# A change to a kernel

A Trainium2 kernel in Tile for eight cores. Each change is traced through the code before it is run; then its result is given, and at the end why.

## The inputs

From the reference program:

~~~python
D_MODEL = 1024
BATCH = 1
SEQ = 1024
DEPTH = 2
GRID_W = 64
CTX_LEN = 256
HEAD_DIM = 64
ROPE_THETA = 10000.0
EPS = 1e-6
Q_BLOCK = 128
NEG_INF = -1e30
ATTN_SCALE = HEAD_DIM ** -0.5
A_HEADS = 8
A_KV_HEADS = 2
B_HEADS = 8
B_KV_HEADS = 2
B_WINDOW = 128
C_WIDTH = 512
C_CONV = 31
D_HEADS = 8
NA_KH = 8
NA_KW = 16
A_Q = A_HEADS * HEAD_DIM
A_KV = A_KV_HEADS * HEAD_DIM
B_Q = B_HEADS * HEAD_DIM
B_KV = B_KV_HEADS * HEAD_DIM
D_W = D_HEADS * HEAD_DIM
EVEN_WIDTHS = (A_Q, A_KV, A_KV, A_Q, B_Q, B_KV, B_KV, B_Q)
ODD_WIDTHS = (C_WIDTH, C_WIDTH, C_WIDTH, D_W, D_W, D_W, D_W)
EVEN_IN = sum(EVEN_WIDTHS)
ODD_IN = sum(ODD_WIDTHS)
EVEN_MIX = A_Q + B_Q
ODD_MIX = C_WIDTH + D_W
kernel_name = "hybrid_dit_ctx_prefix_attn_conv_natten"
_drawn_inputs = setup_float32
def setup_float32(seed: int = 0) -> dict:
    key = jax.random.key(0)
    ks = jax.random.split(key, 24)
    n_even = (DEPTH + 1) // 2
    n_odd = DEPTH // 2
    f32 = jnp.float32
    def nrm(k, shape, scale):
        return jax.random.normal(k, shape, f32) * scale
    return {
        "x": nrm(ks[0], (BATCH, SEQ, D_MODEL), 1.0),
        "c": nrm(ks[1], (BATCH, D_MODEL), 1.0),
        "ctx": nrm(ks[2], (BATCH, CTX_LEN, D_MODEL), 1.0),
        "c_ctx": nrm(ks[3], (D_MODEL,), 1.0),
        "mod_w": nrm(ks[4], (DEPTH, D_MODEL, 3 * D_MODEL), 0.5 * D_MODEL ** -0.5),
        "mod_b": nrm(ks[5], (DEPTH, 3 * D_MODEL), 0.02),
        "norm_g": 1.0 + nrm(ks[6], (DEPTH, D_MODEL), 0.05),
        "ev_w_in": nrm(ks[7], (n_even, D_MODEL, EVEN_IN), D_MODEL ** -0.5),
        "ev_w_out": nrm(ks[8], (n_even, EVEN_MIX, D_MODEL), EVEN_MIX ** -0.5),
        "a_q_gain": 1.0 + nrm(ks[9], (n_even, HEAD_DIM), 0.05),
        "a_k_gain": 1.0 + nrm(ks[10], (n_even, HEAD_DIM), 0.05),
        "b_sink": nrm(ks[11], (n_even, B_HEADS), 0.5),
        "od_w_in": nrm(ks[12], (n_odd, D_MODEL, ODD_IN), D_MODEL ** -0.5),
        "od_w_out": nrm(ks[13], (n_odd, ODD_MIX, D_MODEL), ODD_MIX ** -0.5),
        "c_dw_w": nrm(ks[14], (n_odd, C_CONV, C_WIDTH), C_CONV ** -0.5),
        "c_dw_b": nrm(ks[15], (n_odd, C_WIDTH), 0.02),
        "c_ln_g": 1.0 + nrm(ks[16], (n_odd, C_WIDTH), 0.05),
        "c_ln_b": nrm(ks[17], (n_odd, C_WIDTH), 0.02),
        "d_rpb": nrm(ks[18], (n_odd, D_HEADS, 2 * NA_KH - 1, 2 * NA_KW - 1), 0.1),
        "final_g": 1.0 + nrm(ks[19], (D_MODEL,), 0.05),
    }
def setup_float32(seed=0):
    import zlib
    import numpy as np
    out = dict(_drawn_inputs(seed))
    spreads = {}
    factors = {'ctx': 3.721,
     'mod_b': 5.993,
     'norm_g': 7.612,
     'a_q_gain': 8.0,
     'a_k_gain': 8.0,
     'b_sink': 8.0,
     'c_dw_b': 38.571,
     'c_ln_g': 23.102,
     'c_ln_b': 59.881,
     'd_rpb': 21.711}
    for name, (base, spread) in spreads.items():
        noise = np.random.default_rng([zlib.crc32(name.encode()), seed]).standard_normal(out[name].shape)
        drawn = base * np.exp(spread * noise) if base else spread * noise
        out[name] = __import__('jax').numpy.asarray(drawn.astype(out[name].dtype))
    for name, factor in factors.items():
        out[name] = (out[name] * factor).astype(out[name].dtype)
    return out
def setup_inputs():
    return {k: jnp.asarray(v).astype(jnp.bfloat16) for k, v in setup_float32(0).items()}
~~~

## The kernel

This version passes the check below. Parts that the changes do not touch are left out, as marked.

~~~python
import numpy as np
import ml_dtypes
from concourse import mybir, bass
from concourse.libnrt import PhysicalAddress, logical_to_physical_core_id
from concourse.kernels.custom_comms.operand import get_peer_info
F = mybir.dt.float32
B = mybir.dt.bfloat16
H16 = mybir.dt.float16
R = mybir.dt.float32r
AL = mybir.AluOpType
AF = mybir.ActivationFunctionType
X = mybir.AxisListType.X
RG = [list(range(8))]
NEG = -1.0e30
SYNC_DEP = mybir.DependencyInfo(mybir.DependencyClass.Sync, mybir.DependencyReason.DATA)
SHARD = ("core_a", "core_b", "hbm")
BF = ml_dtypes.bfloat16
def input_shard_spec():
    return {
        "x": (None, SHARD, None),
        "ctx": (None, SHARD, None),
        "mod_w": (None, None, SHARD),
        "mod_b": (None, SHARD),
    }
def _mats():
    i = np.arange(128)
    ident = np.eye(128)
    perm = (i[:, None] == (i[None, :] ^ 1)).astype(np.float32)
    bones = ((i[:, None] // 64) == (i[None, :] // 64)).astype(np.float32)
    sels = [np.repeat(((i % 64) == j).astype(np.float32)[:, None], 128, 1) for j in range(4)]
    ones = np.ones((128, 128))
    return np.concatenate([ident, perm, bones, *sels, ones, ones / 512.0, ident[::-1]], 1).astype(np.float16)
# ... lines 33 to 48 left out
def _bmask():
    i = np.arange(128)
    m = np.zeros((8, 128, 6, 128), np.float32)
    left = np.where(i[None, :] < i[:, None], NEG, 0.0)
    right = np.where(i[None, :] > i[:, None], NEG, 0.0)
    for r in range(8):
        l_ = np.full((128, 128), NEG) if r == 0 else left
        r_ = np.full((128, 128), NEG) if r == 7 else right
        m[r, :, 0], m[r, :, 2], m[r, :, 4], m[r, :, 5] = l_, r_, l_.T, r_.T
    return m.astype(BF)
# ... lines 59 to 73 left out
def kernel(tc, ins, outs):
    from contextlib import ExitStack
    nc = tc.nc
    PE, V, S, G, SY = nc.tensor, nc.vector, nc.scalar, nc.gpsimd, nc.sync
    pid = nc.partition_id()
    b0 = (pid > 2) + (pid > 3) + (pid > 4)
    D = dict(
        mats=nc.inline_tensor(_mats(), name="cmats"),
        ident=nc.inline_tensor(np.eye(128).astype(BF), name="cident"),
# ... lines 83 to 85 left out
        pad=nc.dram_tensor("rpb_pad", [8, 22 * 64], B),
# ... lines 87 to 90 left out
        pw = st.enter_context(tc.sbuf_pool(name="pw", bufs=8))
        pwk = st.enter_context(tc.sbuf_pool(name="pwk", bufs=2))
        _body(tc, nc, ins, outs, D, pc, pw, pwk, pid, b0)
def _body(tc, nc, ins, outs, D, pc, pw, pwk, pid, b0):
    PE, V, S, G, SY = nc.tensor, nc.vector, nc.scalar, nc.gpsimd, nc.sync
    out = outs[0]
    H = (slice(0, 64), slice(64, 128))
    fifo = []
    def paced(o, i, depth=4, after=None):
        d = SY.dma_start(out=o, in_=i)
        if len(fifo) >= depth:
            tc.add_manual_dep(d.ins, fifo[-depth].ins.name, SYNC_DEP)
        if after is not None:
            tc.add_manual_dep(d.ins, after.ins.name, SYNC_DEP)
        fifo.append(d)
        return d
    def wload(t, src, step=2, after=None):
        for k in range(0, 8, step):
            paced(t[:, k:k + step], src[:, k:k + step], after=after)
    def wchunk(tag=None):
        if tag is None:
            return pw.tile([128, 8, 512], B, name="wch", tag="wch")
        return pc.tile([128, 8, 512], B, name="wch" + tag, tag=tag)
    ps = tc.psum_pool(name="ps", bufs=6)
    psA = ps.__enter__()
    def P1(shape=(128, 512), dt=F):
        return psA.tile(list(shape), dt, name="b", tag="b")
    r128 = lambda ap: ap.rearrange("(r f) -> r f", f=128)
    vecc = pc.tile([16, 128], B, name="vecc")
    vecb = pc.tile([24, 128], B, name="vecb")
    identb = pc.tile([128, 128], B, name="identb")
    mats = pc.tile([128, 10 * 128], H16, name="mats")
    xs = pc.tile([128, 1024], B, name="xs", tag="s_a")
    xc = pc.tile([32, 1024], B, name="xc", tag="s_b")
    rope = pc.tile([128, 2, 160], F, name="rope")
    modw = [pc.tile([128, 8, 384], B, name="modw0", tag="slotv2")]
    S.preload_act_table_set("exp_and_others")
    S.dma_start(out=vecc[0:8, :], in_=r128(ins["c"][0]))
    S.dma_start(out=vecc[8:16, :], in_=r128(ins["c_ctx"][:]))
# ... lines 130 to 132 left out
    S.dma_start(out=xc[:], in_=ins["ctx"][0])
    SY.dma_start(out=xs[:], in_=ins["x"][0])
    SY.dma_start(out=modw[0][:, 4:8], in_=mw[0][:, 4:8])
    S.dma_start(out=vecb[0:6, :], in_=ins["mod_b"].rearrange("l (r f) -> (l r) f", f=128))
    S.dma_start(out=vecb[6:22, :], in_=ins["norm_g"].rearrange("l (r f) -> (l r) f", f=128))
# ... lines 138 to 146 left out
    wqt = pc.tile([128, 2, 8, 512], B, name="wqt", tag="slotx")
# ... lines 148 to 151 left out
    sinkr = pc.tile([128, 8], B, name="sinkr")
    paced(sinkr[:], ins["b_sink"][0:1, :].broadcast_to([128, 8]))
    cw = pc.tile([31, 512], B, name="cw")
    paced(cw[:], ins["c_dw_w"][0])
    bmask = pc.tile([128, 6, 128], B, name="bmask")
    paced(bmask[:], D["bmask"][bass.ds(pid, 1)].rearrange("a p c n -> p (a c) n"))
    ident, perm, bones = mats[:, 0:128], mats[:, 128:256], mats[:, 256:384]
# ... lines 159 to 161 left out
    epst = pc.tile([128, 1], F, name="epst")
    V.memset(epst[:], 1e-6)
    mhalf = pc.tile([128, 1], F, name="mhalf")
    V.memset(mhalf[:], -0.5)
    st = pc.tile([128, 2], F, name="st")
    V.memset(st[:], 1024.0)
    onesf = pc.tile([128, 128], F, name="onesf")
    G.memset(onesf[:], 1.0)
    onesb = pc.tile([128, 128], B, name="onesb")
    V.memset(onesb[:], 1.0)
    mineK = pc.tile([128, 320], R, name="mineK")
    mineV = pc.tile([128, 324], H16, name="mineV")
    kvk = pc.tile([128, 10, 320], R, name="kvk", tag="slotk")
    zf = pc.tile([128, 320], F, name="zf")
    V.memset(zf[:], 0.0)
    V.memset(mineV[:, 0:260], 1.0)
    vctx = pc.tile([128, 2, 2, 130], H16, name="vctx")
    G.memset(vctx[:], 1.0)
    mp = {}
    for nm in "ABC":
        mp[nm] = pc.tile([128, 2, 64], B, name="mp" + nm)
        G.memset(mp[nm][:], 0.0)
    for e in (0, 9):
        V.tensor_copy(out=kvk[:, e, :], in_=zf[:])
    tp = P1([128, 16], B)
    PE.transpose(tp[:], vecc[:], identb[0:16, 0:16])
    cT = pc.tile([128, 16], F, name="cT")
    sc1 = pc.tile([128, 16], F, name="sc1")
    S.activation(out=cT[:], in_=tp[:], func=AF.Tanh, scale=0.5)
    scT = pc.tile([128, 8, 4], H16, name="scT")
    V.scalar_tensor_tensor(out=sc1[:], in0=cT[:], scalar=1.0, in1=tp[:], op0=AL.add, op1=AL.mult)
    scv = sc1[:].rearrange("p (c k) -> p k c", c=2)
    V.tensor_copy(out=scT[:, :, 0:2], in_=scv)
    V.tensor_tensor(out=scT[:, :, 2:4], in0=scv, in1=scT[:, :, 0:2], op=AL.subtract)
    xT = pc.tile([128, 8, 160], B, name="xT", tag="sh_xT")
    junk = pwk.tile([128, 8, 160], B, name="sq", tag="sq", bufs=1)
    jf = junk[:].rearrange("p a b -> p (a b)")
    S.activation(out=jf[:, 0:1024], in_=xs[:], func=AF.Square, accum_out=st[:, 0:1])
    S.activation(out=jf[0:32, 0:1024], in_=xc[:], func=AF.Square, accum_out=st[0:32, 1:2])
    def x_half(q):
        t = P1([128, 4, 160], B)
        for k in range(4):
            kk = q * 4 + k
            PE.transpose(t[:, k, 0:128], xs[:, kk * 128:(kk + 1) * 128], identb[:])
            PE.transpose(t[:, k, 128:160], xc[:, kk * 128:(kk + 1) * 128], identb[0:32, 0:32])
        (S.activation(out=xT[:, q * 4:q * 4 + 4, :], in_=t[:], func=AF.Copy) if q else V.tensor_copy(out=xT[:, q * 4:q * 4 + 4, :], in_=t[:]))
    def token_rows(dst, stv, cols):
        for i, (c0, np_) in enumerate(cols):
            dr = pwk.tile([128, 128], F, name="dr", tag="dr")
            V.tensor_scalar(out=dr[0:np_, 0:np_], in0=identb[0:np_, 0:np_], scalar1=stv[0:np_, i:i + 1], scalar2=None, op0=AL.mult)
            PE.matmul(dst[:, c0:c0 + np_], lhsT=onesf[0:np_, :], rhs=dr[0:np_, 0:np_], start=True, stop=True)
    pm = {}
    def mod_mm(l):
        pm[l] = P1([128, 3, 4])
        for j in range(3):
            for k in range(8):
                PE.matmul(pm[l][:, j, :], lhsT=modw[l][:, k, j * 128:(j + 1) * 128], rhs=scT[:, k, :],
                          start=(k == 0), stop=(k == 7))
# ... lines 220 to 222 left out
    vb = pc.tile([128, 24], F, name="vb")
    V.tensor_copy(out=vb[:], in_=tpb[:])
    mod_mm(0)
    V.tensor_scalar(out=st[:], in0=st[:], scalar1=1.0 / 1024, scalar2=1e-6, op0=AL.mult, op1=AL.add)
    G.tensor_tensor(out=st[:], in0=st[:], in1=mhalf[:].broadcast_to([128, 2]), op=AL.pow)
    mm, mg = [None, None], [None, None]
    def mod_fin(l):
        ml = pc.tile([128, 3, 2], F, name=f"ml{l}")
        mm[l] = pc.tile([128, 3, 2], F, name=f"mm{l}")
        mg[l] = pc.tile([128, 8, 6], F, name=f"mg{l}")
        V.scalar_tensor_tensor(out=ml[:], in0=pm[l][:, :, 0:2], scalar=0.5, in1=vb[:, 3 * l:3 * l + 3].unsqueeze(2).broadcast_to([128, 3, 2]),
                               op0=AL.mult, op1=AL.add)
        V.scalar_tensor_tensor(out=mm[l][:], in0=pm[l][:, :, 2:4], scalar=0.5, in1=ml[:], op0=AL.mult, op1=AL.add)
# ... lines 236 to 238 left out
    def modparts(l):
        m = mg[l][:].rearrange("p r (a c) -> p (r a) c", c=2)
        a = pc.tile([128, 8, 2], F, name=f"moda{l}")
        g = vb[:, 6 + 8 * l:14 + 8 * l].unsqueeze(2).broadcast_to([128, 8, 2])
        V.scalar_tensor_tensor(out=a[:], in0=m[:, 8:16, :], scalar=1.0, in1=g, op0=AL.add, op1=AL.mult)
        return a, m[:, 0:8, :], m[:, 16:24, :]
    def rsqrt_act(o, src, scale):
        S.activation(out=o, in_=src, func=AF.Ln, scale=scale, bias=epst[:, 0:1])
        S.activation(out=o, in_=o, func=AF.Exp, scale=-0.5)
    def xnorm(src, rs, n, gp=()):
        xn = pc.tile([128, 8, 160], F, name="xn" + n, tag="slotr" if n == "0" else "slotx")
        for q in range(4):
            (G if q in gp else V).tensor_tensor(out=xn[:, 2 * q:2 * q + 2, :], in0=src[:, 2 * q:2 * q + 2, :],
                                                in1=rs[:].unsqueeze(1).broadcast_to([128, 2, 160]), op=AL.mult)
        return xn
    def modulate(xn, a, b, eng):
        hT = pc.tile([128, 8, 160], H16, name="hT", tag="hT")
        G.tensor_tensor(out=xn[:, :, 128:160], in0=xn[:, :, 128:160], in1=a[:, :, 1].unsqueeze(2).broadcast_to([128, 8, 32]), op=AL.mult)
        for k in range(8):
            if eng[k] == "S":
                S.activation(out=hT[:, k, 0:128], in_=xn[:, k, 0:128], func=AF.Identity, scale=a[:, k, 0:1], bias=b[:, k, 0:1])
            else:
                e = V if eng[k] == "V" else G
                e.tensor_scalar(out=hT[:, k, 0:128], in0=xn[:, k, 0:128], scalar1=a[:, k, 0:1], scalar2=b[:, k, 0:1],
                                op0=AL.mult, op1=AL.add)
        V.tensor_tensor(out=hT[:, :, 128:160], in0=xn[:, :, 128:160], in1=b[:, :, 1].unsqueeze(2).broadcast_to([128, 8, 32]), op=AL.add)
        return hT
    def warm(n, rhs):
        p = P1()
        for _ in range(n):
            PE.matmul(p[:], lhsT=onesb[:], rhs=rhs, start=True, stop=True)
    with tc.collective(replica_groups=RG, shared_outs=[mg[0][:]], sems=1) as cc:
        n = cc.remote_dma_broadcast_einops(mg[0][:], mm[0][:].rearrange("p a b -> p (a b)"), remote_sem=cc.sems[0],
# ... lines 272 to 274 left out
        warm(9, mats[:, 0:512])
        xn0 = xnorm(xT[:], rsb, "0")
        cc.wait_inc(cc.sems[0], n, acquire=[mg[0][:]])
    permr = pc.tile([128, 128], R, name="permr")
    bonesr = pc.tile([128, 128], R, name="bonesr")
    V.tensor_copy(out=permr[:], in_=perm)
    V.tensor_copy(out=bonesr[:], in_=bones)
    qgain = pc.tile([128, 1], F, name="qgain")
    V.tensor_scalar(out=qgain[:], in0=vb[:, 22:23], scalar1=0.125, scalar2=None, op0=AL.mult)
    kgain = vb[:, 23:24]
    a0, sh0, gate0 = modparts(0)
    hT = modulate(xn0, a0, sh0, "VSGVSVSG")
    kvv = pc.tile([128, 10, 324], H16, name="kvv", tag="slotv2")
    for e in (0, 9):
        V.memset(kvv[:, e, :], 0.0)
    fl = lambda t: t.rearrange("p a b -> p (a b)")
    def rope_pre(raw, n, normed, gain):
        xg = pwk.tile([128, 2, 160], R, name="xg", tag="xg")
        S.activation(out=xg[:, 0:n], in_=raw, func=AF.Identity, scale=gain)
        s_ = None
        if normed:
            s_ = pwk.tile([128, 2, 160], R, name="sqh", tag="sqh", bufs=2)
            S.activation(out=s_[:, 0:n], in_=raw, func=AF.Square)
        t1 = pwk.tile([128, 2, 160], F, name="t1", tag="t1", bufs=3)
        if n == 2:
            G.tensor_tensor(out=t1[:], in0=xg[:], in1=rope[:, 0, :].unsqueeze(1).broadcast_to([128, n, 160]), op=AL.mult)
        else:
            V.scalar_tensor_tensor(out=t1[:, 0:n], in0=raw, scalar=gain, in1=rope[:, 0, :].unsqueeze(1).broadcast_to([128, n, 160]),
                                   op0=AL.mult, op1=AL.mult)
        return xg, t1, s_, n
    def rope_post(pre, dst, addeng):
# ... lines 306 to 308 left out
        sw = P1([128, 512])
        PE.matmul(sw[:, 0:w], lhsT=permr[:], rhs=fl(xg[:, 0:n]), start=True, stop=True)
        if s_ is not None:
            pz = P1([128, 512])
            PE.matmul(pz[:, 0:w], lhsT=bonesr[:], rhs=fl(s_[:, 0:n]), start=True, stop=True)
            rs = pwk.tile([128, 2, 160], F, name="rsh", tag="rsh", bufs=1)
            rsqrt_act(fl(rs[:, 0:n]), pz[:, 0:w], 1.0 / 64)
        t2 = pwk.tile([128, 2, 160], F, name="t2", tag="t2")
        V.tensor_tensor(out=t2[:, 0:n], in0=sw[:, 0:w].rearrange("p (a b) -> p a b", a=n),
                        in1=rope[:, 1, :].unsqueeze(1).broadcast_to([128, n, 160]), op=AL.mult)
        if rs is None:
            return addeng.tensor_tensor(out=dst, in0=t1[:, 0:n], in1=t2[:, 0:n], op=AL.add)
        else:
            addeng.tensor_tensor(out=t1[:, 0:n], in0=t1[:, 0:n], in1=t2[:, 0:n], op=AL.add)
            return V.tensor_tensor(out=dst, in0=t1[:, 0:n], in1=rs[:, 0:n], op=AL.mult)
    pre = []
    for ab in range(2):
        kp = P1([128, 1, 160])
        for k in range(8):
            PE.matmul(kp[:, 0, :], lhsT=wkv[:, k, ab * 256:ab * 256 + 128], rhs=hT[:, k, :], start=(k == 0), stop=(k == 7))
        pre.append(rope_pre(kp[:], 1, ab == 0, kgain if ab == 0 else 1.0))
    vcp = P1([128, 2, 32])
    for ab in range(2):
# ... lines 332 to 340 left out
    S.activation(out=mineV[:, 0:260].rearrange("p (a c) -> p a c", c=65)[:, :, 0:64],
                 in_=vp[:].rearrange("p a (v d) -> p (a v) d", v=2), func=AF.Copy)
    S.activation(out=mineV[:, 260:324], in_=vcp[:].rearrange("p a b -> p (a b)"), func=AF.Copy)
    wload(wbg, wi[:, :, 2048:2560], after=kdone)
    wload(wag, wi[:, :, 768:1280])
    rp = pc.tile([8, 22 * 64], B, name="rp", tag="s_c")
# ... lines 347 to 350 left out
    modw.append(pc.tile([128, 8, 384], B, name="modw1", tag="slotr"))
    paced(modw[1][:], mw[1])
    paced(D["pad"][:, :], rp[:])
    nmask = pc.tile([128, 640], B, name="nmask")
    paced(nmask[:], D["nmask"][bass.ds(pid, 1)].rearrange("a p n -> p (a n)"))
    biasD = pc.tile([128, 8, 896], B, name="biasD")
# ... lines 357 to 363 left out
    for hf in range(2):
# ... lines 365 to 369 left out
    def wload1(nm, c0, tag=None, after=None):
        wl[nm] = wchunk(tag)
        wload(wl[nm], wod[:, :, c0:c0 + 512], after=after)
    wload1("dk", 2048)
    wload1("dv", 2560)
    qA = pc.tile([128, 4, 160], R, name="qA", tag="sh_qA")
    qB = pc.tile([128, 4, 160], R, name="qB", tag="sh_qB")
    u0 = pc.tile([128, 8, 160], H16, name="u0", tag="sh_u0")
    def head_proj(w, jj):
        p = P1([128, 2, 160])
        for j2 in range(2):
            for k in range(8):
                for v in range(2):
                    c0 = v * 256 + (jj * 2 + j2) * 64
                    PE.matmul(p[v * 64:v * 64 + 64, j2, :], lhsT=w[:, k, c0:c0 + 64], rhs=hT[:, k, :],
                              start=(k == 0), stop=(k == 7))
        return p
    def q_unit(ab, jj):
        p = head_proj((waq, wbq)[ab], jj)
        return rope_pre(p[:], 2, ab == 0, qgain[:, 0:1] if ab == 0 else 0.125), (qA, qB)[ab][:, jj * 2:jj * 2 + 2, :]
    def g_mm(ab, jj):
        return head_proj((wag, wbg)[ab], jj), ab, jj
    def g_fin(pu):
        p, ab, jj = pu
        th = pwk.tile([128, 2, 160], H16, name="th", tag="th")
        S.activation(out=th[:], in_=p[:], func=AF.Tanh, scale=0.5)
        u = u0[:, ab * 4 + jj * 2:ab * 4 + jj * 2 + 2, :]
        S.activation(out=u, in_=p[:], func=AF.Copy)
        G.tensor_scalar(out=th[:], in0=th[:], scalar1=1.0, scalar2=None, op0=AL.add)
        G.tensor_tensor(out=u, in0=th[:], in1=u, op=AL.mult)
    def g_unit(ab, jj):
        g_fin(g_mm(ab, jj))
    kwin = pc.tile([128, 3, 128], R, name="kwin", tag="sh_kwin")
    vwin = pc.tile([128, 3, 130], H16, name="vwin")
    kctx = pc.tile([128, 2, 8, 32], R, name="kctx", tag="sh_kctx")
    vcT = pc.tile([128, 2, 8, 32], H16, name="vcT", tag="sh_vcT")
    qctx = pc.tile([128, 2, 4, 32], R, name="qctx", tag="sh_qctx")
# ... lines 407 to 416 left out
        V.tensor_copy(out=kwin[:], in_=kvk[:, bass.ds(pid, 3), 160:288])
        V.tensor_copy(out=kctx[:, 1], in_=kvk[:, 1:9, 288:320])
        rope_post(*pq[3], V)
        V.tensor_copy(out=kctx[:, 0], in_=kvk[:, 1:9, 128:160])
        S.preload_act_table_set("exp_and_others")
        G.tensor_copy(out=qctx[:, 1], in_=qB[:, :, 128:160])
        G.tensor_copy(out=qctx[:, 0], in_=qA[:, :, 128:160])
        cc.wait_inc(cc.sems[1], nv, acquire=[kvv[:]])
    G.tensor_copy(out=vcT[:], in_=kvv[:, 1:9, 260:324].rearrange("p r (a c) -> p a r c", a=2))
    G.tensor_copy(out=vwin[:], in_=kvv[:, bass.ds(pid, 3), 130:260])
    flat = lambda t: t.rearrange("p a b -> p (a b)")
    def ktile(ab, half, t):
        if t < 2:
            return flat(kctx[half, ab, 4 * t:4 * t + 4, :])
        return kvk[half, t - 1, 0:128] if ab == 0 else kwin[half, t - 2, :]
    def vtile(ab, t):
        if t < 2:
            return vctx[:, t, ab, :]
        return kvv[:, t - 1, 0:130] if ab == 0 else vwin[:, t - 2, :]
    qs = (qA, qB)
    MM = lambda o, l, r, a, b: PE.matmul(o, lhsT=l, rhs=r, start=a, stop=b, skip_group_check=True)
    mxA = pc.tile([128, 3, 8], F, name="mxA")
    mxB = pc.tile([128, 2, 8], F, name="mxB")
    mxC = pc.tile([128, 2, 2], F, name="mxC")
    def p1B(j):
        s2 = [P1(), P1()]
        for v in range(2):
            MM(s2[v][:, 0:384], qB[H[v], j, 0:128], kwin[H[v], :, :], True, False)
        for v in range(2):
            MM(s2[v][:, 384:512], qB[H[v], j, 0:128], ktile(1, H[v], 0), False, True)
        for v in range(2):
            V.tensor_tensor_reduce(out=s2[v][:], in0=s2[v][:], in1=bmask[:, 0:4, :].rearrange("p a b -> p (a b)"), scale=1.0,
                                   scalar=-1.0e30, op0=AL.add, op1=AL.max, accum_out=mxB[:, 0, v * 4 + j:v * 4 + j + 1])
    def p1Bx():
        s2 = [P1([128, 4, 128]), P1([128, 4, 128])]
        for j in range(4):
            for v in range(2):
                MM(s2[v][:, j, :], qB[H[v], j, 0:128], ktile(1, H[v], 1), j == 0, j == 3)
        for v in range(2):
            V.reduce_max(mxB[:, 1, v * 4:v * 4 + 4], s2[v][:], axis=X)
    def p1C():
        s2 = [P1([128, 2, 256]), P1([128, 2, 256])]
        for ab in range(2):
            for v in range(2):
                MM(s2[v][:, ab, :], flat(qctx[H[v], ab]), flat(kctx[H[v], ab]), ab == 0, ab == 1)
        for v in range(2):
            V.reduce_max(mxC[:, v, :], s2[v][:], axis=X)
    def p1A(j, c):
        s2 = [P1(), P1()]
        for v in range(2):
            MM(s2[v][:], qA[H[v], j, 0:128], kvk[H[v], 1 + 4 * c:5 + 4 * c, 0:128], True, True)
        for v in range(2):
            V.reduce_max(mxA[:, c, v * 4 + j:v * 4 + j + 1], s2[v][:], axis=X)
    def p1Ax(jp):
        s2 = [P1([128, 2, 256]), P1([128, 2, 256])]
        for j in range(2):
            for v in range(2):
                MM(s2[v][:, j, :], qA[H[v], jp * 2 + j, 0:128], flat(kctx[H[v], 0]), j == 0, j == 1)
        for v in range(2):
            V.reduce_max(mxA[:, 2, v * 4 + jp * 2:v * 4 + jp * 2 + 2], s2[v][:], axis=X)
    def mrows_t(nm):
        tpx = P1([128, 128], B)
        PE.transpose(tpx[:], flat(mp[nm][:]), identb[:])
        mt = pc.tile([128, 128], B, name="mt" + nm)
        V.tensor_copy(out=mt[:], in_=tpx[:])
        return mt
    sinkf = pc.tile([128, 8], F, name="sinkf")
    sinkcf = pc.tile([128, 2], F, name="sinkcf")
    V.tensor_copy(out=sinkf[:], in_=sinkr[:])
    for j in range(4):
        V.tensor_copy(out=sinkcf[j * 32:(j + 1) * 32, :], in_=sinkf[j * 32:(j + 1) * 32, j::4])
    og = pc.tile([128, 8, 160], H16, name="og", tag="sh_og")
    def p2Q(ab, t):
        stl = [P1([128, 4, 128]), P1([128, 4, 128])]
        for v in range(2):
            MM(stl[v][:], ktile(ab, H[v], t), qs[ab][H[v], :, 0:128], True, False)
        return stl
    def p2S(ab, mt, t, stl=None):
# ... lines 495 to 503 left out
        pt = pwk.tile([128, 2, 4, 128], H16, name="pt", tag="pt", bufs=3)
# ... lines 505 to 507 left out
    def p2V(acc, ab, pt, t, nt):
        vt = vtile(ab, t)
        for v in range(2):
            for j in range(4):
                MM(acc[:, v, j * 65:(j + 1) * 65], pt[:, v, j, :], vt[:, v * 65:(v + 1) * 65], t == 0 and j == 0, t == nt - 1)
    def fin_norm(acc, es):
        accv = acc[:, :, 0:260].rearrange("p v (j c) -> p v j c", c=65)
        den = pwk.tile([128, 2, 4], F, name="den", tag="den")
# ... lines 516 to 519 left out
        V.reciprocal(out=den[:], in_=den[:])
        V.tensor_scalar(out=den[:], in0=den[:], scalar1=0.5, scalar2=None, op0=AL.mult)
        o = pwk.tile([128, 4, 2, 64], H16, name="o", tag="o")
# ... lines 523 to 525 left out
    def fin_gate(ab, o):
        tpo = P1([128, 4, 128], H16)
        for j in range(4):
            PE.transpose(tpo[:, j, :], flat(o[:, j]), ident)
        V.tensor_tensor(out=og[:, ab * 4:ab * 4 + 4, 0:128], in0=tpo[:], in1=u0[:, ab * 4:ab * 4 + 4, 0:128], op=AL.mult)
# ... lines 531 to 533 left out
    cwT = pc.tile([128, 4, 31], H16, name="cwT")
    S.activation(out=cwT[:], in_=tpw[:, :, 0:31], func=AF.Copy, scale=0.5)
# ... lines 536 to 542 left out
    mB = pc.tile([128, 8], F, name="mB")
    V.tensor_tensor(out=mB[:], in0=mxB[:, 0], in1=mxB[:, 1], op=AL.max)
    V.tensor_tensor(out=mB[:], in0=mB[:], in1=sinkf[:], op=AL.max)
    V.tensor_scalar(out=mp["B"][:, :, 0:4], in0=mB[:].rearrange("p (v j) -> p v j", v=2), scalar1=-1.0, scalar2=None, op0=AL.mult)
# ... lines 547 to 550 left out
    V.tensor_tensor(out=mxC[:, :, 1], in0=mxC[:, :, 1], in1=sinkcf[:], op=AL.max)
    V.tensor_scalar(out=mp["C"][:, :, 0:2], in0=mxC[:], scalar1=-1.0, scalar2=None, op0=AL.mult)
    esB = pc.tile([128, 2, 4], F, name="esB")
    V.tensor_tensor(out=esB[:], in0=sinkf[:].rearrange("p (v j) -> p v j", v=2), in1=mp["B"][:, :, 0:4], op=AL.add)
    esC = pc.tile([128, 2], F, name="esC")
    V.tensor_tensor(out=esC[:], in0=sinkcf[:], in1=mp["C"][:, :, 1], op=AL.add)
    S.activation(out=esB[:], in_=esB[:], func=AF.Exp)
    S.activation(out=esC[:], in_=esC[:], func=AF.Exp)
# ... lines 559 to 561 left out
        for ab in range(2):
            PE.transpose(tpv[:, t, ab, :], flat(vcT[:, ab, 4 * t:4 * t + 4, :]), ident)
    S.activation(out=vctx[:].rearrange("p t a (v c) -> p (t a v) c", v=2)[:, :, 0:64],
                 in_=tpv[:].rearrange("p t a (v c) -> p (t a v) c", v=2), func=AF.Copy)
# ... lines 566 to 573 left out
        G.tensor_tensor(out=biasD[:, h, 0:640], in0=biasD[:, h, 0:640], in1=nmask[:], op=AL.add)
    cc.wait_inc(cc.sems[0], nm1, acquire=[mg[1][:]])
    cm.__exit__(None, None, None)
    diag = []
    def mkdiag():
        i = len(diag)
        dg_ = pw.tile([128, 31, 128], H16, name="dg_", tag="wch")
        diag.append(dg_)
        G.tensor_tensor(out=dg_[:], in0=ident.unsqueeze(1).broadcast_to([128, 31, 128]),
                        in1=cwT[:, i].unsqueeze(2).broadcast_to([128, 31, 128]), op=AL.mult)
    mkdiag()
    mkdiag()
    accB = psA.tile([128, 2, 512], F, name="pv", tag="pv", bufs=1)
# ... lines 587 to 600 left out
    mA = pc.tile([128, 8], F, name="mA")
# ... lines 602 to 605 left out
    for t in range(2):
        for ab in range(2):
            for v in range(2):
                MM(stc[v][:, t, ab, :], ktile(ab, H[v], t), flat(qctx[H[v], ab]), t == 0 and ab == 0, False)
    for t in range(2):
        for ab in range(2):
            for v in range(2):
                MM(stc[v][:, t, ab, :], sel[ab][H[v], :], mtC[H[v], :], False, t == 1 and ab == 1)
    ptc = pc.tile([128, 2, 2, 2, 128], H16, name="ptc", tag="s_c")
# ... lines 615 to 619 left out
    accA = psA.tile([128, 2, 512], F, name="pv", tag="pv", bufs=1)
    pend = None
    for t in range(10):
        pt = p2S(0, mtA, t, early[t] if t < 2 else None)
        if t == 0:
            pvc = P1([128, 2, 2, 65])
# ... lines 626 to 629 left out
            dnc = pc.tile([128, 2, 2], F, name="dnc")
            V.tensor_copy(out=dnc[:, 0, :], in_=pvc[:, 0, :, 64])
            V.tensor_tensor(out=dnc[:, 1, :], in0=pvc[:, 1, :, 64], in1=esC[:], op=AL.add)
            V.reciprocal(out=dnc[:], in_=dnc[:])
            V.tensor_scalar(out=dnc[:], in0=dnc[:], scalar1=0.5, scalar2=None, op0=AL.mult)
            oc = pc.tile([128, 2, 2, 64], H16, name="oc")
            V.tensor_tensor(out=oc[:], in0=pvc[:, :, :, 0:64], in1=dnc[:].unsqueeze(3).broadcast_to([128, 2, 2, 64]), op=AL.mult)
        if t == 2:
            fin_gate(1, oB)
            rows3 = pc.tile([128, 3, 512], B, name="rows3", tag="s_c")
            for i, nm in enumerate(("c_ln_g", "c_ln_b", "c_dw_b")):
                paced(rows3[:, i, :], ins[nm][0:1, :].broadcast_to([128, 512]))
            fgB = pc.tile([128, 1024], B, name="fgB", tag="s_b")
            paced(fgB[:], ins["final_g"][:].unsqueeze(0).broadcast_to([128, 1024]))
        if t in (1, 3, 4, 6, 8, 9):
            if t in (1, 6):
                diag.append(pw.tile([128, 31, 128], H16, name="dg_", tag="wch"))
            for z in range(2):
                q0 = ((1, 3, 4).index(t) if t < 5 else (6, 8, 9).index(t)) * 2 + z
                a_, b_ = q0 * 31 // 6, (q0 + 1) * 31 // 6
                V.tensor_tensor(out=diag[-1][:, a_:b_], in0=ident.unsqueeze(1).broadcast_to([128, b_ - a_, 128]),
                                in1=cwT[:, len(diag) - 1, a_:b_].unsqueeze(2).broadcast_to([128, b_ - a_, 128]), op=AL.mult)
        if t == 4:
            a1, sh1, gate1 = modparts(1)
            G1 = pc.tile([128, 1024], H16, name="G1", tag="s_a")
        if t in (5, 7):
            gp = P1()
            for k in range(4):
                kk = (t - 5) * 2 + k
                dr = pwk.tile([128, 128], F, name="dr", tag="dr")
                V.tensor_scalar(out=dr[:], in0=identb[:], scalar1=gate1[:, kk, 0:1], scalar2=None, op0=AL.mult)
                PE.matmul(gp[:, k * 128:(k + 1) * 128], lhsT=onesf[:], rhs=dr[:], start=True, stop=True)
            V.tensor_copy(out=G1[:, (t - 5) * 256:(t - 5) * 256 + 512], in_=gp[:])
        if t == 3:
            tpc = P1([128, 2, 128], H16)
            for ab in range(2):
                PE.transpose(tpc[:, ab, :], flat(oc[:, ab]), ident)
            V.tensor_tensor(out=og[:, :, 128:160], in0=tpc[:].rearrange("p a (j q) -> p (a j) q", j=4), in1=u0[:, :, 128:160], op=AL.mult)
        if pend is not None:
            p2V(accA, 0, pend, t - 1, 10)
        pend = pt
# ... lines 671 to 673 left out
    def wo_mm(n2, fs):
        for i in range(2):
            nn = n2 * 2 + i
            for f in fs:
                MM(yps[n2][:, i, :], wo0[nn // 4][:, f, (nn % 4) * 128:(nn % 4) * 128 + 128], og[:, f, :], i == 0 and f == 4, i == 1 and f == 3)
    for n2 in range(4):
        wo_mm(n2, (4, 5, 6, 7))
    fin_gate(0, oA)
    S.preload_act_table_set("natural_log_exp_and_others")
    wload1("cgl", 512, tag="slotk")
    wload1("cv", 0, tag="slotv2")
    x1 = pc.tile([128, 8, 160], F, name="x1", tag="slotr")
    ug = pc.tile([128, 10, 120], H16, name="ug", tag="sh_qB")
    V.memset(ug[:, 0, :], 0.0)
    V.memset(ug[:, 9, :], 0.0)
    sq1 = pwk.tile([128, 8, 160], B, name="sq", tag="sq", bufs=1)
    ss1 = P1([128, 160])
    def ssmm(n2):
        for k in (2 * n2, 2 * n2 + 1):
            PE.matmul(ss1[:], lhsT=onesb[:], rhs=sq1[:, k, :], start=(k == 0), stop=(k == 7))
    for n2 in range(4):
        yp = yps[n2]
        wo_mm(n2, (0, 1, 2, 3))
        for i in range(2):
            nn = n2 * 2 + i
            for c, sl in ((0, slice(0, 128)), (1, slice(128, 160))):
                V.scalar_tensor_tensor(out=x1[:, nn, sl], in0=yp[:, i, sl], scalar=gate0[:, nn, c:c + 1], in1=xT[:, nn, sl],
                                       op0=AL.mult, op1=AL.add)
            S.activation(out=sq1[:, nn, :], in_=x1[:, nn, :], func=AF.Square)
        if n2:
            ssmm(n2 - 1)
    ssmm(3)
    warm(7, wl["dk"][:, 0, :])
    rs1 = pc.tile([128, 160], F, name="rs1")
    rsqrt_act(rs1[:], ss1[:], 1.0 / 1024)
    S.preload_act_table_set("exp_and_others")
    xn1 = xnorm(x1[:], rs1, "1", gp=(3,))
    hT1 = modulate(xn1, a1, sh1, "VSVGVSGS")
    ps.__exit__(None, None, None)
    ps2 = tc.psum_pool(name="ps2", bufs=2)
    psB = ps2.__enter__()
    def P1(shape=(128, 512), dt=F):
        return psB.tile(list(shape), dt, name="pj", tag="pj")
    def P2():
        return psB.tile([128, 1024], F, name="big", tag="big")
    wload1("dq", 1536)
    wload1("cg", 1024)
    mine1 = pc.tile([128, 1280], H16, name="mine1", tag="sh_og")
    kvg1 = pc.tile([128, 10240], H16, name="kvg1", tag="slotx")
    kg = kvg1[:, 0:5120].rearrange("p (r c) -> p r c", r=8)
    vg = kvg1[:, 5120:10240].rearrange("p (r c) -> p r c", r=8)
    uE = pc.tile([128, 4, 158], H16, name="uE", tag="sh_kwin")
    ush = pc.tile([128, 4, 30], H16, name="ush")
    vctx1 = pc.tile([128, 2, 512], H16, name="vctx1", tag="sh_qA")
    q1 = pc.tile([128, 4, 128], H16, name="q1", tag="sh_qctx")
    def proj1(nm):
        p = P1([128, 4, 128])
        for i in range(4):
            for k in range(8):
                PE.matmul(p[:, i, :], lhsT=wl[nm][:, k, i * 128:(i + 1) * 128], rhs=hT1[:, k, 0:128],
                          start=(k == 0), stop=(k == 7))
        return p
    def tokproj(nm):
        p = P1()
        for k in range(8):
            PE.matmul(p[:], lhsT=hT1[:, k, 0:128], rhs=wl[nm][:, k, :], start=(k == 0), stop=(k == 7))
        return p
    def gate(p, shape, name):
        th = pwk.tile(shape, H16, name="thg", tag="thg", bufs=1)
        S.activation(out=th[:], in_=p[:], func=AF.Tanh, scale=0.5)
        u = pc.tile(shape, H16, name=name)
        V.scalar_tensor_tensor(out=u[:], in0=th[:], scalar=1.0, in1=p[:], op0=AL.add, op1=AL.mult)
        return u
    for i2 in range(2):
        kp = P1([128, 2, 160])
        for i in range(2):
            for k in range(8):
                c0 = (i2 * 2 + i) * 128
                PE.matmul(kp[:, i, :], lhsT=wl["dk"][:, k, c0:c0 + 128], rhs=hT1[:, k, :], start=(k == 0), stop=(k == 7))
        (V.tensor_copy(out=mine1[:, 320:640], in_=flat(kp[:])) if i2 else
         S.activation(out=mine1[:, 0:320], in_=flat(kp[:]), func=AF.Copy))
    kvw = pc.tile([128, 5120], H16, name="kvw", tag="slotk")
    with tc.collective(replica_groups=RG, shared_outs=[kvg1[:], ug[:]], sems=3) as cc:
        nk1 = cc.remote_dma_broadcast_einops(kg, mine1[:, 0:640], remote_sem=cc.sems[0], repeat="R p f -> S p R f")
        pg = proj1("cgl")
        thg = pwk.tile([128, 4, 128], H16, name="thg", tag="thg", bufs=1)
# ... lines 760 to 783 left out
    identf = pc.tile([128, 128], F, name="identf")
    ugv = ug[:].rearrange("p r (a b) -> p r a b", a=4)
    vcT1 = pc.tile([128, 4, 8, 32], H16, name="vcT1", tag="sh_vcT1")
    G.tensor_copy(out=vcT1[:].rearrange("p i r c -> p r i c"), in_=vg[:, :, 512:640].rearrange("p r (i c) -> p r i c", i=4))
    G.tensor_copy(out=vw1, in_=vg[:, bass.ds(b0, 5), 0:512])
    acc = psB.tile([128, 512], F, name="pv", tag="pv", bufs=1)
    cps = psB.tile([128, 512], F, name="cv", tag="cv", bufs=1)
    den1 = pc.tile([128, 8], F, name="den1")
    prs, pTs = {}, {}
    def nS(h):
        i, v = h // 2, h % 2
        s_ = P2()
        lq = q1[H[v], i, :]
        MM(s_[:, 0:512], lq, kw1[H[v], i, 0:4, :], True, True)
        MM(s_[:, 512:640], lq, kw1[H[v], i, 4, :], True, False)
        MM(s_[:, 640:896], lq, kg[H[v], :, i * 160 + 128:i * 160 + 160], False, True)
        m = pwk.tile([128, 1], F, name="m1", tag="m1", bufs=4)
        tr = V.tensor_tensor_reduce(out=s_[:, 0:896], in0=s_[:, 0:896], in1=biasD[:, h, :], scale=1.0, scalar=-1.0e30,
                               op0=AL.add, op1=AL.max, accum_out=m[:])
        V.tensor_scalar(out=m[:], in0=m[:], scalar1=-1.0, scalar2=None, op0=AL.mult)
        pr = pwk.tile([128, 896], H16, name="pr", tag="pt", bufs=3)
        S.activation(out=pr[:], in_=s_[:, 0:896], func=AF.Exp, bias=m[:, 0:1], accum_out=den1[:, h:h + 1])
        prs[h] = pr
        return tr
    def nT(h):
        tp = P1([128, 7, 128], H16)
        for t in range(7):
            PE.transpose(tp[:, t, :], prs[h][:, t * 128:(t + 1) * 128], ident)
        pT = pwk.tile([128, 7, 128], H16, name="pT", tag="pT", bufs=2)
        (V.tensor_copy(out=pT[:], in_=tp[:]) if h % 2 == 0 else S.activation(out=pT[:], in_=tp[:], func=AF.Copy))
        pTs[h] = pT
    def nV(h):
        for t in range(7):
            vt = (vw1[:, t] if t < 5 else vctx1[:, t - 5])[:, h * 64:(h + 1) * 64]
            MM(acc[:, h * 64:(h + 1) * 64], pTs[h][:, t, :], vt, t == 0, t == 6)
    og1 = pc.tile([128, 8, 128], H16, name="og1", tag="sh_u0")
    ofin = {}
    def nFa(i):
        dd = pwk.tile([128, 2], F, name="dd", tag="dd", bufs=2)
        V.reciprocal(out=dd[:], in_=den1[:, 2 * i:2 * i + 2])
        V.tensor_scalar(out=dd[:], in0=dd[:], scalar1=0.5, scalar2=None, op0=AL.mult)
        o = pwk.tile([128, 2, 64], H16, name="o1", tag="o1")
        V.tensor_tensor(out=o[:], in0=acc[:, i * 128:(i + 1) * 128].rearrange("p (a c) -> p a c", a=2),
                        in1=dd[:].unsqueeze(2).broadcast_to([128, 2, 64]), op=AL.mult)
        ofin[i] = o
    def nFb(i):
        o = ofin[i]
        tpo = P1([128, 128])
        PE.matmul(tpo[:], lhsT=flat(o[:]), rhs=flip, start=True, stop=True)
        V.tensor_tensor(out=og1[:, 4 + i, :], in0=tpo[:], in1=udg[:, i, :], op=AL.mult)
    def conv(i):
        for t in range(31):
            MM(cps[:, i * 128:(i + 1) * 128], uE[:, i, t:t + 128], diag[i][:, t, :], False, t == 30)
    def fold(q, hf, eng):
        eng.tensor_tensor(out=wo1[hf][:, 2 * q:2 * q + 2], in0=wo1[hf][:, 2 * q:2 * q + 2],
                          in1=G1[:, hf * 512:(hf + 1) * 512].unsqueeze(1).broadcast_to([128, 2, 512]), op=AL.mult)
    t0_ = nS(0)
    wload1("dg", 3072, after=t0_)
    nS(1)
    ucg = gate(tokproj("cg"), [128, 512], "ucg")
    V.tensor_copy(out=uE[:, :, 0:15].unsqueeze(1), in_=ugv[:, bass.ds(pid, 1), :, 15:30])
    V.tensor_copy(out=uE[:, :, 143:158].unsqueeze(1), in_=ugv[:, bass.ds(pid + 2, 1), :, 0:15])
    wo1 = [wchunk(), wchunk("slotv2")]
    wo1s = ins["od_w_out"][0].rearrange("(k p) n -> p k n", p=128)
    for q in range(4):
        for hf in range(2):
            paced(wo1[hf][:, 2 * q:2 * q + 2], wo1s[:, 2 * q:2 * q + 2, hf * 512:(hf + 1) * 512])
    MM(cps[:], onesb[0:1, :], rows3[0:1, 2, :], True, False)
    conv(0)
    for t in range(2):
        tp = P1([128, 4, 128], H16)
        for i in range(4):
            PE.transpose(tp[:, i, :], flat(vcT1[:, i, 4 * t:4 * t + 4, :]), ident)
        S.activation(out=vctx1[:, t], in_=flat(tp[:]), func=AF.Copy)
    for q in range(2):
        for hf in range(2):
            fold(q, hf, G)
    nT(0)
    nS(2)
    V.tensor_copy(out=identf[:], in_=ident)
    conv(1)
    nT(1)
    nV(0)
    nS(3)
    conv(2)
    nT(2)
    nV(1)
    nS(4)
    conv(3)
    nT(3)
    nV(2)
    nS(5)
    bn = pc.tile([128, 6], F, name="bn")
    mv = pc.tile([128, 4], F, name="mv")
    V.bn_stats(out=bn[:], in_=cps[:])
    V.bn_aggr(out=mv[:, 0:2], in_=bn[:])
    V.tensor_scalar(out=mv[:, 2:3], in0=mv[:, 1:2], scalar1=1e-6, scalar2=None, op0=AL.add)
    G.tensor_tensor(out=mv[:, 3:4], in0=mv[:, 2:3], in1=mhalf[:], op=AL.pow)
    for hf in range(2):
        fold(2, hf, G)
    udg = gate(proj1("dg"), [128, 4, 128], "udg")
    nT(4)
    nV(3)
    nS(6)
    cz = pc.tile([128, 2, 512], H16, name="cz", tag="sh_kctx")
    V.tensor_scalar(out=cz[:, 0], in0=cps[:], scalar1=mv[:, 0:1], scalar2=mv[:, 3:4], op0=AL.subtract, op1=AL.mult)
    V.tensor_tensor(out=cz[:, 1], in0=cz[:, 0], in1=rows3[:, 0], op=AL.mult)
    V.tensor_tensor(out=cz[:, 1], in0=cz[:, 1], in1=rows3[:, 1], op=AL.add)
    thc = pwk.tile([128, 512], H16, name="thg", tag="thg", bufs=1)
    S.activation(out=thc[:], in_=cz[:, 1], func=AF.Tanh, scale=0.5)
    nFa(0)
    nFa(1)
    nT(5)
    nV(4)
    nS(7)
    S.preload_act_table_set("natural_log_exp_and_others")
    V.scalar_tensor_tensor(out=cz[:, 1], in0=thc[:], scalar=1.0, in1=cz[:, 1], op0=AL.add, op1=AL.mult)
    V.scalar_tensor_tensor(out=cz[:, 0], in0=cz[:, 1], scalar=0.25, in1=ucg[:], op0=AL.mult, op1=AL.mult)
    nFb(0)
    nFb(1)
    nT(6)
    nV(5)
    nFa(2)
    tpc = P1([128, 4, 128], H16)
    for i in range(4):
        PE.transpose(tpc[:, i, :], cz[:, 0, i * 128:(i + 1) * 128], ident)
    S.activation(out=og1[:, 0:4, :], in_=tpc[:], func=AF.Copy)
    for hf in range(2):
        fold(3, hf, V)
    y2 = P2()
    for k in range(8):
        MM(y2[:, k * 128:(k + 1) * 128], x1[:, k, 0:128], identf[:], k % 4 == 0, False)
    def wo1_mm(hf, f):
        MM(y2[:, hf * 512:(hf + 1) * 512], og1[:, f, :], wo1[hf][:, f, :], False, f == 7)
    nFb(2)
    nT(7)
    nV(6)
    for f in range(4):
        for hf in range(2):
            wo1_mm(hf, f)
    nV(7)
    for f in (4, 5, 6):
        for hf in range(2):
            wo1_mm(hf, f)
    nFa(3)
    nFb(3)
    osend = pc.tile([128, 1024], B, name="osend", tag="s_a")
    sqj = pc.tile([128, 512], B, name="sqj", tag="sh_qctx")
    ssf = pc.tile([128, 4], F, name="ssf")
    for hf in range(2):
        wo1_mm(hf, 7)
        S.activation(out=sqj[:], in_=y2[:, hf * 512:(hf + 1) * 512], func=AF.Square, accum_out=ssf[:, hf:hf + 1])
        if hf == 0:
            V.tensor_scalar(out=ssf[:, 2:3], in0=ssf[:, 0:1], scalar1=1.0 / 1024, scalar2=1e-6, op0=AL.mult, op1=AL.add)
    S.activation(out=ssf[:, 3:4], in_=ssf[:, 1:2], func=AF.Ln, scale=1.0 / 1024, bias=ssf[:, 2:3])
    S.activation(out=ssf[:, 3:4], in_=ssf[:, 3:4], func=AF.Exp, scale=-0.5)
# ... lines 940 to 959 left out
~~~

## The check

Each version is built for the chip and then run in the instruction-level simulator with its race detector on. The run must end, and the outputs must be finite and agree with the reference within bounds. A version can fail by a data race, a semaphore race, a deadlock, NaN or inf, wrong values, a read of memory that it has not written, or a refusal by the build. The simulator fills memory that was never written with NaN and refuses most reads of bytes that still belong to an earlier tile. Tile gives a tile its slot at its first write; tiles of one tag take their slots in the order in which the code first writes them, while other ready work may be reordered; a deadlock over slots is found when the kernel is built.

## Change 1, to the kernel above

~~~diff
--- before.py
+++ after.py
@@ -283,7 +283,7 @@
     V.tensor_scalar(out=qgain[:], in0=vb[:, 22:23], scalar1=0.125, scalar2=None, op0=AL.mult)
     kgain = vb[:, 23:24]
     a0, sh0, gate0 = modparts(0)
-    hT = modulate(xn0, a0, sh0, "VSGVSVSG")
+    hT = modulate(xn0, a0, sh0, "VSVSVSVS")
     kvv = pc.tile([128, 10, 324], H16, name="kvv", tag="slotv2")
     for e in (0, 9):
         V.memset(kvv[:, e, :], 0.0)
@@ -641,30 +641,28 @@
                 paced(rows3[:, i, :], ins[nm][0:1, :].broadcast_to([128, 512]))
             fgB = pc.tile([128, 1024], B, name="fgB", tag="s_b")
             paced(fgB[:], ins["final_g"][:].unsqueeze(0).broadcast_to([128, 1024]))
-        if t in (1, 3, 4, 6, 8, 9):
-            if t in (1, 6):
-                diag.append(pw.tile([128, 31, 128], H16, name="dg_", tag="wch"))
+        if t in (1, 5):
+            diag.append(pw.tile([128, 31, 128], H16, name="dg_", tag="wch"))
+        if t:
+            q0 = (t - 1) % 4
             for z in range(2):
-                q0 = ((1, 3, 4).index(t) if t < 5 else (6, 8, 9).index(t)) * 2 + z
-                a_, b_ = q0 * 31 // 6, (q0 + 1) * 31 // 6
-                V.tensor_tensor(out=diag[-1][:, a_:b_], in0=ident.unsqueeze(1).broadcast_to([128, b_ - a_, 128]),
-                                in1=cwT[:, len(diag) - 1, a_:b_].unsqueeze(2).broadcast_to([128, b_ - a_, 128]), op=AL.mult)
-        if t == 4:
+                a_, b_ = (q0 * 2 + z) * 31 // 8, (q0 * 2 + z + 1) * 31 // 8
+                if t < 9:
+                    V.tensor_tensor(out=diag[-1][:, a_:b_], in0=ident.unsqueeze(1).broadcast_to([128, b_ - a_, 128]),
+                                    in1=cwT[:, len(diag) - 1, a_:b_].unsqueeze(2).broadcast_to([128, b_ - a_, 128]), op=AL.mult)
+        if t == 3:
             a1, sh1, gate1 = modparts(1)
             G1 = pc.tile([128, 1024], H16, name="G1", tag="s_a")
-        if t in (5, 7):
+        if t in (3, 6):
+            grow = pwk.tile([128, 4, 128], F, name="grow", tag="sq", bufs=1)
+            for k in range(4):
+                kk = (t - 3) // 3 * 4 + k
+                V.tensor_scalar(out=grow[:, k], in0=identb[:], scalar1=gate1[:, kk, 0:1], scalar2=None, op0=AL.mult)
+        if t in (5, 8):
             gp = P1()
             for k in range(4):
-                kk = (t - 5) * 2 + k
-                dr = pwk.tile([128, 128], F, name="dr", tag="dr")
-                V.tensor_scalar(out=dr[:], in0=identb[:], scalar1=gate1[:, kk, 0:1], scalar2=None, op0=AL.mult)
-                PE.matmul(gp[:, k * 128:(k + 1) * 128], lhsT=onesf[:], rhs=dr[:], start=True, stop=True)
-            V.tensor_copy(out=G1[:, (t - 5) * 256:(t - 5) * 256 + 512], in_=gp[:])
-        if t == 3:
-            tpc = P1([128, 2, 128], H16)
-            for ab in range(2):
-                PE.transpose(tpc[:, ab, :], flat(oc[:, ab]), ident)
-            V.tensor_tensor(out=og[:, :, 128:160], in0=tpc[:].rearrange("p a (j q) -> p (a j) q", j=4), in1=u0[:, :, 128:160], op=AL.mult)
+                PE.matmul(gp[:, k * 128:(k + 1) * 128], lhsT=onesf[:], rhs=grow[:, k], start=True, stop=True)
+            V.tensor_copy(out=G1[:, (t - 5) // 3 * 512:(t - 5) // 3 * 512 + 512], in_=gp[:])
         if pend is not None:
             p2V(accA, 0, pend, t - 1, 10)
         pend = pt
@@ -706,9 +704,9 @@
     warm(7, wl["dk"][:, 0, :])
     rs1 = pc.tile([128, 160], F, name="rs1")
     rsqrt_act(rs1[:], ss1[:], 1.0 / 1024)
+    xn1 = xnorm(x1[:], rs1, "1", gp=(3,))
+    hT1 = modulate(xn1, a1, sh1, "SSVVVSSV")
     S.preload_act_table_set("exp_and_others")
-    xn1 = xnorm(x1[:], rs1, "1", gp=(3,))
-    hT1 = modulate(xn1, a1, sh1, "VSVGVSGS")
     ps.__exit__(None, None, None)
     ps2 = tc.psum_pool(name="ps2", bufs=2)
     psB = ps2.__enter__()
@@ -839,10 +837,9 @@
                           in1=G1[:, hf * 512:(hf + 1) * 512].unsqueeze(1).broadcast_to([128, 2, 512]), op=AL.mult)
     t0_ = nS(0)
     wload1("dg", 3072, after=t0_)
-    nS(1)
-    ucg = gate(tokproj("cg"), [128, 512], "ucg")
     V.tensor_copy(out=uE[:, :, 0:15].unsqueeze(1), in_=ugv[:, bass.ds(pid, 1), :, 15:30])
     V.tensor_copy(out=uE[:, :, 143:158].unsqueeze(1), in_=ugv[:, bass.ds(pid + 2, 1), :, 0:15])
+    nS(1)
     wo1 = [wchunk(), wchunk("slotv2")]
     wo1s = ins["od_w_out"][0].rearrange("(k p) n -> p k n", p=128)
     for q in range(4):
@@ -850,24 +847,25 @@
             paced(wo1[hf][:, 2 * q:2 * q + 2], wo1s[:, 2 * q:2 * q + 2, hf * 512:(hf + 1) * 512])
     MM(cps[:], onesb[0:1, :], rows3[0:1, 2, :], True, False)
     conv(0)
+    nT(0)
+    nS(2)
+    ucg = gate(tokproj("cg"), [128, 512], "ucg")
+    conv(1)
+    nT(1)
     for t in range(2):
         tp = P1([128, 4, 128], H16)
         for i in range(4):
             PE.transpose(tp[:, i, :], flat(vcT1[:, i, 4 * t:4 * t + 4, :]), ident)
         S.activation(out=vctx1[:, t], in_=flat(tp[:]), func=AF.Copy)
+    nS(3)
+    V.tensor_copy(out=identf[:], in_=ident)
     for q in range(2):
         for hf in range(2):
             fold(q, hf, G)
-    nT(0)
-    nS(2)
-    V.tensor_copy(out=identf[:], in_=ident)
-    conv(1)
-    nT(1)
     nV(0)
-    nS(3)
     conv(2)
+    nV(1)
     nT(2)
-    nV(1)
     nS(4)
     conv(3)
     nT(3)
@@ -879,53 +877,52 @@
     V.bn_aggr(out=mv[:, 0:2], in_=bn[:])
     V.tensor_scalar(out=mv[:, 2:3], in0=mv[:, 1:2], scalar1=1e-6, scalar2=None, op0=AL.add)
     G.tensor_tensor(out=mv[:, 3:4], in0=mv[:, 2:3], in1=mhalf[:], op=AL.pow)
-    for hf in range(2):
-        fold(2, hf, G)
+    for q in (2, 3):
+        for hf in range(2):
+            fold(q, hf, G)
     udg = gate(proj1("dg"), [128, 4, 128], "udg")
     nT(4)
     nV(3)
+    nFa(0)
+    nFa(1)
     nS(6)
+    nT(5)
+    nV(4)
+    nS(7)
     cz = pc.tile([128, 2, 512], H16, name="cz", tag="sh_kctx")
     V.tensor_scalar(out=cz[:, 0], in0=cps[:], scalar1=mv[:, 0:1], scalar2=mv[:, 3:4], op0=AL.subtract, op1=AL.mult)
     V.tensor_tensor(out=cz[:, 1], in0=cz[:, 0], in1=rows3[:, 0], op=AL.mult)
     V.tensor_tensor(out=cz[:, 1], in0=cz[:, 1], in1=rows3[:, 1], op=AL.add)
     thc = pwk.tile([128, 512], H16, name="thg", tag="thg", bufs=1)
     S.activation(out=thc[:], in_=cz[:, 1], func=AF.Tanh, scale=0.5)
-    nFa(0)
-    nFa(1)
-    nT(5)
-    nV(4)
-    nS(7)
-    S.preload_act_table_set("natural_log_exp_and_others")
-    V.scalar_tensor_tensor(out=cz[:, 1], in0=thc[:], scalar=1.0, in1=cz[:, 1], op0=AL.add, op1=AL.mult)
-    V.scalar_tensor_tensor(out=cz[:, 0], in0=cz[:, 1], scalar=0.25, in1=ucg[:], op0=AL.mult, op1=AL.mult)
     nFb(0)
     nFb(1)
     nT(6)
     nV(5)
     nFa(2)
-    tpc = P1([128, 4, 128], H16)
-    for i in range(4):
-        PE.transpose(tpc[:, i, :], cz[:, 0, i * 128:(i + 1) * 128], ident)
-    S.activation(out=og1[:, 0:4, :], in_=tpc[:], func=AF.Copy)
-    for hf in range(2):
-        fold(3, hf, V)
+    V.scalar_tensor_tensor(out=cz[:, 1], in0=thc[:], scalar=1.0, in1=cz[:, 1], op0=AL.add, op1=AL.mult)
+    V.scalar_tensor_tensor(out=cz[:, 0], in0=cz[:, 1], scalar=0.25, in1=ucg[:], op0=AL.mult, op1=AL.mult)
+    nT(7)
+    S.preload_act_table_set("natural_log_exp_and_others")
     y2 = P2()
     for k in range(8):
         MM(y2[:, k * 128:(k + 1) * 128], x1[:, k, 0:128], identf[:], k % 4 == 0, False)
     def wo1_mm(hf, f):
         MM(y2[:, hf * 512:(hf + 1) * 512], og1[:, f, :], wo1[hf][:, f, :], False, f == 7)
+    nV(6)
     nFb(2)
-    nT(7)
-    nV(6)
+    tpc = P1([128, 4, 128], H16)
+    for i in range(4):
+        PE.transpose(tpc[:, i, :], cz[:, 0, i * 128:(i + 1) * 128], ident)
+    S.activation(out=og1[:, 0:4, :], in_=tpc[:], func=AF.Copy)
+    nV(7)
+    nFa(3)
+    for f in (4, 5, 6):
+        for hf in range(2):
+            wo1_mm(hf, f)
     for f in range(4):
         for hf in range(2):
             wo1_mm(hf, f)
-    nV(7)
-    for f in (4, 5, 6):
-        for hf in range(2):
-            wo1_mm(hf, f)
-    nFa(3)
     nFb(3)
     osend = pc.tile([128, 1024], B, name="osend", tag="s_a")
     sqj = pc.tile([128, 512], B, name="sqj", tag="sh_qctx")
~~~

### Trace

1. Hunks in order.
 - `hT = modulate(...)`: engine string only; the G entries go to S or V.
 - Loop `for t in range(10)`: diag[2] and diag[3] are built over t=1..4 and 5..8. `modparts(1)` moves to t=3. The per-k `dr` tiles become `grow` (tag `sq`, bufs=1) at t=3 and 6. The `gp` matmuls run at t=5 and 8. The `if t == 3:` block with `tpc`, `oc` and `og[:, :, 128:160]` is deleted.
 - `preload_act_table_set("exp_and_others")` moves behind `xnorm`/`modulate`, and the layer-1 engine string changes.
 - Odd-layer start: the uE copies come before `nS(1)`; `ucg`, the vctx1 transposes, the identf copy and folds 0 and 1 come later.
 - Odd-layer end: fold 3 moves to G; `nFa`, `nS(7)`, `cz`, `tpc`, `nT(7)`, `nV`, `wo1_mm` are reordered (tags pj, big, pT, o1, sh_kctx).

2. First hunk. "VSVSVSVS" has eight letters for k=0..7. S runs `AF.Identity` with [128,1] scale and bias from SBUF; V runs `tensor_scalar`. Both write `hT[:, k, 0:128]`. The 32 context columns are written by the separate G and V lines. All 160 columns are covered, and nothing changes in allocation.

3. diag bounds. At t=1, q0=0: z=0 gives 0..3 and z=1 gives 3..7. At t=2: 7..11, 11..15. At t=4, q0=3: 6*31//8=23..27 and 27..31. Coverage is 0..31 without a gap. `len(diag)-1` is 2 after the append at t=1 (two `mkdiag()` calls came before) and 3 after t=5. At t=9, q0=0, but `if t < 9` stops the write. All four diags are complete before `conv`.

4. grow and G1. Is gate1 ready at t=3? `cc.wait_inc(cc.sems[0], nm1, acquire=[mg[1][:]])` stands before the loop, and `modparts(1)` runs in the same trip just above. Indices: t=3 gives kk=0..3; t=6 gives (6-3)//3*4=4, so kk=4..7. `gp` at t=5 goes to G1 0:512; at t=8, (8-5)//3*512=512 gives 512:1024. Does the single `sq` slot cycle? Its owners in order are junk, grow at t=3, grow at t=6, sq1. The first grow is last read by the matmuls at t=5, before the t=6 write; the second is last read at t=8, before sq1 is first written. grow is 4*128*4=2048 bytes against junk's 8*160*2=2560, so the slot does not grow.

5. The deleted block. The old code held `V.tensor_tensor(out=og[:, :, 128:160], in0=tpc[:]..., in1=u0[:, :, 128:160], op=AL.mult)`. Does any new line write those columns? The added lines of all hunks name `diag`, `grow`, `gp`, `G1`, `ucg`, `cz`, `tpc` and `wo1_mm`; none contains `oc` or `og[`. The later added `tpc` transposes `cz` and feeds `og1`, another tile.

6. Other writers of og in the unchanged text: `fin_gate` writes `og[:, ab * 4:ab * 4 + 4, 0:128]`, columns 0..127 only. `og = pc.tile([128, 8, 160], H16, name="og", tag="sh_og")` gets no memset. Lines 671 to 673, between the loop and `wo_mm`, are left out, as is the short gap after `fin_gate`. Both are unchanged, and the passing code already had its writer of columns 128..159 in the deleted block. `oc` is still computed at t=0 and now has no printed reader.

7. Readers. `wo_mm` issues `MM(yps[n2][:, i, :], wo0[...], og[:, f, :], ...)`, with `og[:, f, :]` covering all 160 columns. The first call is n2=0, f=4: the moving operand has 128 columns from `fin_gate(1, oB)` and 32 columns that no printed line writes. Does the slot hold something older? The only other printed tile of `sh_og` is mine1, which comes later. On the printed text, then, og is the first owner and the 32 columns hold the simulator's NaN fill.

8. Spread. `x1[:, nn, 128:160]` is formed from `yp[:, i, 128:160]` times gate0 plus xT, so it inherits the NaN. It passes through sq1 and ss1 to rs1 for context tokens, then to `hT1[:, :, 128:160]`, then to the context keys in `kp` copied into mine1 and broadcast as kg. In `nS`, `MM(s_[:, 640:896], lq, kg[..., 128:160 part])` places them in every score row. This is no dead computation: the outputs would be reached, but the first offence is the matmul read in `wo_mm`.

9. Table preload order. `modulate` on S uses Identity; the Trainium skill, on ScalarE's table sets, says cheap functions such as identity appear in every set as filler and that a load is placed before an activation that needs one. Moving the preload affects time only.

10. Early odd-layer reorder. wo1's first writes now precede the `tokproj("cg")` read. Does wo1[0] need cg's slot? The printed wch tiles before it, backwards, are dg, cg, dq, diag3, diag2, diag1, diag0: seven tiles with eight slots. The remaining slot belongs to an older tile, whose later readers among the printed lines lie before this point, so no printed wait closes a cycle. `prs` (tag pt, 3): nS(3) reuses nS(0)'s slot, read by nT(0), which comes earlier. pT (2): nT(2) follows nV(0). vctx1 is copied before nV(0).

11. Late odd-layer reorder. nFa(0) and nFa(1) follow nV(3), so heads 0..3 in acc are complete. nV(4) with start on the bank clears bits, not data, per the Trainium skill's PSUM page, so finished heads survive. nT(7) needs pTs[5]'s slot, released by nV(5) before it. `wo1_mm` f=4,5,6 needs nFb(0..2), and f=0..3 needs the og1 copy; both are written above them. f=7 still comes last. fold on G takes SBUF operands only, which GpSimd may access. y2 takes a `big` slot after nS(6) and nS(7) have been consumed.

12. Weighing. The moved work closes, in indices and in slots. One fault remains, and it is certain on every schedule: og columns 128..159 lose their only printed writer while `wo_mm` still reads them. The forecast is a read of never-written memory at the first `wo_mm`; its NaN would spread to the outputs if the read itself were let through.

Verdict before the run: it reads memory that it has not written, or goes out of bounds (chance of passing: 3 in 100).

### Result

The version read memory that it had not written, or went out of bounds.

~~~text
concourse.bass_interp.WorkerFailure: Worker process crashed during simulation: 1 (exit code 1), 2 (exit code 1), 3 (exit code 1), 4 (exit code 1), 5 (exit code 1), 6 (exit code 1), 7 (exit code 1), 8 (exit code 1)
Worker 1 raised RuntimeError: Attempt to read data for sbuf tensor og_631 (id: 97) accessed memory that's partially uninitialized
(The other workers' errors are in this exception's `raised`, and on stderr.)
~~~

## Trying a fix

Steps 5 to 7 found it: the message's `og_631` is the tile `og`, and "partially uninitialized" fits its columns 128 to 159, written before only by the deleted `if t == 3:` block. The repair returns that block to the loop, where `oc`, `u0` and a `b` slot served it before.

~~~diff
--- before.py
+++ after.py
@@ -664,4 +664,9 @@
                 PE.matmul(gp[:, k * 128:(k + 1) * 128], lhsT=onesf[:], rhs=grow[:, k], start=True, stop=True)
             V.tensor_copy(out=G1[:, (t - 5) // 3 * 512:(t - 5) // 3 * 512 + 512], in_=gp[:])
+        if t == 3:
+            tpc = P1([128, 2, 128], H16)
+            for ab in range(2):
+                PE.transpose(tpc[:, ab, :], flat(oc[:, ab]), ident)
+            V.tensor_tensor(out=og[:, :, 128:160], in0=tpc[:].rearrange("p a (j q) -> p (a j) q", j=4), in1=u0[:, :, 128:160], op=AL.mult)
         if pend is not None:
             p2V(accA, 0, pend, t - 1, 10)
~~~

The block writes all eight rows of `og[:, :, 128:160]` before `wo_mm` reads them; `fin_gate` supplies the other columns. `oc` is complete since t=0, and `tpc` takes one of the six `b` slots at the same trip as in the passing kernel. The new `gp` trips are 5 and 8, so they do not meet it. The remaining risk is a fault in the late reordering that the first one hid; the printed slot orders `pT`, `pt`, `o1` and `big` all close, so it weighs little. Chance of passing: 92 in 100.

The patched version passed the check.

The run bears out the cause and the patch: with the block back at `t == 3`, the read is gone and no second fault shows. The patched version was not run on a chip. It cures the fault, since the columns get their attention values again. It gives up only the removal of that block. By the printed code another trip of the loop after t=0 would also write the columns in time, but no run tried it. No run tested the other hunks alone.

## Why change 1 failed

The rule that decides the case, that a version can fail by a read of memory that it has not written, here a plain matmul's read, comes from the stated check. Before the change, the block at t=3 stood ahead of the first `wo_mm` call and so protected its read.

A chip would be harmed (not run): whatever bytes lay there would enter `x1[:, nn, 128:160]` and, through `ss1` and `hT1`, the context keys, so the result would be wrong.

The trace in hindsight. Steps 5 to 7 decided it. Step 10's list of the printed `wch` tiles stops short: behind `diag0` come `wload1("dv", 2560)` and `wload1("dk", 2048)`, which also take `wch` by default. Its conclusion still holds, since seven tiles lie in eight slots and `wo1[0]` can take the slot of an older tile; on the printed text that may be `dv`, whose reader stands in left-out lines. Steps 6 and 7 left open whether a left-out line fills the columns; the failing run and the pass with the block back settle that none did so before the read. The patched version, which keeps the other edits, settles the doubts on bounds, slots and order in steps 3, 4, 10 and 11 for the simulator.

To carry over. When a change deletes a block that writes a slice of a tile, search the added lines for the same slice, and compare the ranges of the writers that remain ahead of each read with the range that the read takes.
